# A change to a kernel

A Trainium2 kernel in raw Bass. Each change is traced through the code before it is run; then its result is given, and at the end why.

## The inputs

From the reference program:

~~~python
D_MODEL = 1024
BATCH = 1
SEQ = 1024
DEPTH = 1
DEC_BATCH = 1
DEC_SEQ = 32
PAST_LEN = 2048
CHUNK = 64
Q_BLOCK = 128
EPS = 1e-6
SB_HEADS = 8
SB_DIM = 64
SB_W = SB_HEADS * SB_DIM
MLA_HEADS = 8
MLA_NOPE = 64
MLA_ROPE = 32
MLA_V = 64
Q_RANK = 384
KV_RANK = 256
ROPE_THETA = 10000.0
MLA_W = MLA_HEADS * MLA_V
MIX_W = SB_W + MLA_W
SPLITS = (SB_W, 2 * SB_W, 3 * SB_W, 3 * SB_W + Q_RANK, 3 * SB_W + Q_RANK + KV_RANK)
IN_COLS = 3 * SB_W + Q_RANK + KV_RANK + MLA_ROPE
N_GROUPS = 4
EXP_PER_GROUP = 8
N_EXPERTS = N_GROUPS * EXP_PER_GROUP
TOP_K = 2
D_EXPERT = 256
kernel_name = 'streaming_hybrid_sb_mla_hmoe'
_drawn_inputs = setup_inputs
def setup_inputs(seed: int = 0) -> dict:
    key = jax.random.key(seed)
    ks = iter(jax.random.split(key, 48))
    f32 = jnp.float32
    def nrm(shape, scale=1.0):
        return jax.random.normal(next(ks), shape, f32) * scale
    def gain(n):
        return 1.0 + nrm((DEPTH, n), 0.05)
    D = D_MODEL
    return {
        'x_prompt': nrm((BATCH, SEQ, D)),
        'x_sample': nrm((DEC_BATCH, DEC_SEQ, D)),
        'cache_sb_k': nrm((DEPTH, DEC_BATCH, PAST_LEN, SB_HEADS, SB_DIM)),
        'cache_sb_v': nrm((DEPTH, DEC_BATCH, PAST_LEN, SB_HEADS, SB_DIM)),
        'cache_mla_ckv': nrm((DEPTH, DEC_BATCH, PAST_LEN, KV_RANK)),
        'cache_mla_kpe': nrm((DEPTH, DEC_BATCH, PAST_LEN, MLA_ROPE)),
        'c_prompt': nrm((BATCH, D)),
        'c_sample': nrm((DEC_BATCH, D)),
        'w_ada': nrm((DEPTH, D, 6 * D), 0.5 * D ** -0.5),
        'b_ada': nrm((DEPTH, 6 * D), 0.02),
        'g_mix': gain(D),
        'w_in': nrm((DEPTH, D, IN_COLS), D ** -0.5),
        'g_sb_q': gain(SB_DIM),
        'g_sb_k': gain(SB_DIM),
        'g_qa': gain(Q_RANK),
        'w_qb': nrm((DEPTH, Q_RANK, MLA_HEADS * (MLA_NOPE + MLA_ROPE)), Q_RANK ** -0.5),
        'g_kva': gain(KV_RANK),
        'w_kvb': nrm((DEPTH, KV_RANK, MLA_HEADS * (MLA_NOPE + MLA_V)), KV_RANK ** -0.5),
        'g_mq_nope': gain(MLA_NOPE),
        'g_mk_nope': gain(MLA_NOPE),
        'g_mq_pe': gain(MLA_ROPE),
        'g_mk_pe': gain(MLA_ROPE),
        'w_out': nrm((DEPTH, MIX_W, D), MIX_W ** -0.5),
        'g_ffn': gain(D),
        'w_rg': nrm((DEPTH, D, N_GROUPS), D ** -0.5),
        'b_rg': nrm((DEPTH, N_GROUPS), 0.01),
        'w_re': nrm((DEPTH, D, N_EXPERTS), D ** -0.5),
        'b_re': nrm((DEPTH, N_EXPERTS), 0.01),
        'w_gate': nrm((DEPTH, N_EXPERTS, D, D_EXPERT), D ** -0.5),
        'w_up': nrm((DEPTH, N_EXPERTS, D, D_EXPERT), D ** -0.5),
        'w_down': nrm((DEPTH, N_EXPERTS, D_EXPERT, D), D_EXPERT ** -0.5),
    }
def setup_inputs(seed=0):
    import zlib
    import numpy as np
    out = dict(_drawn_inputs(seed))
    spreads = {}
    factors = {'cache_sb_k': 5.928,
     'cache_mla_ckv': 5.691,
     'cache_mla_kpe': 8.0,
     'g_sb_q': 8.0,
     'g_qa': 8.0,
     'w_qb': 2.675,
     'g_mq_nope': 8.0,
     'g_mk_nope': 8.0,
     'g_mq_pe': 8.0,
     'g_ffn': 3.109,
     'b_rg': 8.0,
     'b_re': 8.0}
    for name, (base, spread) in spreads.items():
        noise = np.random.default_rng([zlib.crc32(name.encode()), seed]).standard_normal(out[name].shape)
        drawn = base * np.exp(spread * noise) if base else spread * noise
        out[name] = __import__('jax').numpy.asarray(drawn.astype(out[name].dtype))
    for name, factor in factors.items():
        out[name] = (out[name] * factor).astype(out[name].dtype)
    return out
~~~

## The kernel

This version passes the check below. Parts that the changes do not touch are left out, as marked.

~~~python
from contextlib import ExitStack
import numpy as np
import concourse.bass as bass
from concourse import mybir
F32 = mybir.dt.float32
BF16 = mybir.dt.bfloat16
U32 = mybir.dt.uint32
I32 = mybir.dt.int32
ALU = mybir.AluOpType
ACT = mybir.ActivationFunctionType
AX = mybir.AxisListType
P = 128
D = 1024
KD = D // P
SEQ, DEC, PAST = 1024, 32, 2048
PT = SEQ // P
NT = PT + 1
TOK = SEQ + DEC
# ... lines 19 to 26 left out
NG, EPG, NE, DE = 4, 8, 32, 256
SB_SCALE = SBD ** -0.5
MLA_SCALE = MK ** -0.5
PTILES = PAST // P
# ... lines 31 to 36 stand in the diff
               ("g_mk_pe", ROPE), ("g_kva", KR), ("g_qa", QR), ("b_rg", NG), ("b_re", NE)):
    ROWS[_n] = (_at, _at + _w)
    _at += _w
ROWW = _at
W_IN_PARTS = ((3 * SBW, INC), (0, SBW), (SBW, 2 * SBW), (2 * SBW, 3 * SBW))
VEC = {"b_ada": (0, 48), "g_mix": (48, 56), "g_ffn": (56, 64), "c_prompt": (64, 72), "c_sample": (72, 80)}
class Steps:
    def __init__(self, engine, sem):
        self.engine, self.sem, self.base, self.n, self.total = engine, sem, 0, 0, 0
    def __call__(self, ins):
        ins.then_inc(self.sem, 1)
        self.n += 1
        self.engine.wait_ge(self.sem, self.base + self.n)
    def enter(self, turn, per):
        self.base, self.n, self.per = self.total + turn * per, 0, per
    def leave(self, turns):
        assert self.n == self.per, (self.n, self.per)
        self.total += turns * self.per
        self.base, self.n = self.total, 0
    def straight(self):
        self.total += self.n
        self.base, self.n = self.total, 0
class Memory:
    def __init__(self, nc, stack):
        self.nc, self.stack = nc, stack
    def sb(self, name, shape, dt=F32):
        t = self.stack.enter_context(self.nc.sbuf_tensor(name, shape, dt))
        return t
    def ps(self, name, shape, dt=F32):
        return self.stack.enter_context(self.nc.psum_tensor(name, shape, dt))
    def sems(self, names):
        made = [self.nc.alloc_semaphore(n) for n in names.split()]
        USED.extend(made)
        return made
# ... lines 71 to 75 left out
def phase_a(nc, io, g):
    with ExitStack() as stack:
# ... lines 78 to 83 left out
        sig = m.sb("sig", [P, 16])
# ... lines 85 to 102 left out
        def _(sp):
# ... lines 104 to 118 left out
        def _(pool):
            step = Steps(pool, pool_step)
            step(nc.gpsimd.memset(g.ident[:], 0.0))
            step(nc.gpsimd.affine_select(out=g.ident[:], in_=g.ident[:], compare_op=ALU.not_equal, fill=1.0,
                                         base=0, pattern=[[-1, P]], channel_multiplier=1))
# ... lines 124 to 212 left out
def phase_b(nc, io, g):
    with ExitStack() as stack:
        m = Memory(nc, stack)
        x, x_in = g.x, g.x_in
        hT = m.sb("b_hT", [P, KD, P])
# ... lines 218 to 235 left out
        TA, TB, X = (m.ps(n, [P, 512]) for n in ("b_TA", "b_TB", "b_X"))
# ... lines 237 to 245 left out
        row = {n: g.rows[:, a:b] for n, (a, b) in ROWS.items()}
# ... lines 247 to 250 left out
        def tiles(engine, body, steps=None):
# ... lines 252 to 279 left out
            def body(i):
                T = width(i)
                if not last(i):
                    sp.wait_ge(ht_mm, i + 1)
                    if last(i + 1):
                        sp.dma_start(x[0:DEC, :], io["x_sample"]).then_inc(x_in, 16)
                    else:
                        sp.dma_start(x[:], io["x_prompt"][bass.ds((i + 1) * P, P), :]).then_inc(x_in, 16)
                sp.wait_ge(kpe_done, i + 1)
                sp.dma_start(out("o_ckv", i), ckv[0:T, :]).then_inc(st_ckv, 16)
                sp.dma_start(out("o_kpe", i), kpe[0:T, ROPE:2 * ROPE]).then_inc(st_kpe, 16)
                if not (isinstance(i, int) and i == 0):
                    queries_out(i - 1)
                sp.wait_ge(qk_norm, i + 1)
                sp.dma_start(out("o_k", i), qk[0:T, SBH:, :].rearrange("p h d -> p (h d)")).then_inc(st_k, 16)
                sp.wait_ge(v_evac, i + 1)
                sp.dma_start(out("o_v", i), g.v_sb[0:T, i, :]).then_inc(st_v, 16)
# ... lines 297 to 303 left out
            def transposes(dst, src, w, n, T, sem, wait):
                for s, v in wait:
                    pe.wait_ge(s, v)
                for j in range(n):
                    end = nc.tensor.transpose(dst[0:w, j * P:j * P + T], src(j), g.ident[0:T, 0:T])
                end.then_inc(sem, 1)
# ... lines 310 to 648 left out
        S, M = (m.ps(n, [P, 512]) for n in ("c_S", "c_M"))
# ... lines 650 to 662 left out
        def tiles(engine, parts, steps=None, per=0):
            def step(j, b):
                for lag, part in parts:
                    if not isinstance(j, int) or 0 <= 2 * j + b - lag < PTILES:
                        part(j * 2 + (b - lag), (b - lag) % 2, j + (b - lag) // 2)
# ... lines 668 to 680 left out
        def later(t, than=0):
            return not isinstance(t, int) or t > than
# ... lines 683 to 700 left out
            def body(t, b, n):
                rows = bass.ds(t * P, P)
                if later(t, 1):
                    sp.wait_ge(t1b, t - 1)
                sp.dma_start(cc[:, b], io["cache_mla_ckv"][rows, :]).then_inc(cc_in[b], 16)
                if later(t, 1):
                    sp.wait_ge(kn_done, t - 1)
                sp.dma_start(pc[:, b], io["cache_mla_kpe"][rows, :]).then_inc(pc_in[b], 16)
                sp.dma_start(v_s[:, bass.ds(t, 1), :], io["cache_sb_v"][rows, :].unsqueeze(1)).then_inc(v_in, 16)
                if later(t, 1):
                    sp.wait_ge(sum_mm, t - 1)
                sp.dma_start(wa[:, b], w_ada[:, :, bass.ds(8 * ACOLS + t * ACOLS, ACOLS)]).then_inc(wa_in[b], 16)
                if later(t, 1):
                    sp.wait_ge(t1a, t - 1)
                sp.dma_start(kc[:, b], io["cache_sb_k"][rows, :]).then_inc(kc_in[b], 16)
# ... lines 716 to 985 left out
            def shares(a):
                nc.vector.tensor_tensor(z[:, a, :], stick[:, a, 1:], stick[:, a, 0:SKEYS], ALU.subtract
                                        ).then_inc(prob, 1)
# ... lines 989 to 1037 left out
def phase_e(nc, io, g):
    with ExitStack() as stack:
# ... lines 1040 to 1092 left out
        def _(pool):
# ... lines 1094 to 1105 left out
            def scale(n):
                t, p = UNITS[n]
                W = (t + 1) * P
# ... lines 1109 to 1189 left out
            def products(n):
                t, p = UNITS[n]
                pe.wait_ge(ts_out, before(n + 1))
                pe.wait_ge(dv_done, t + 1)
                if n:
                    pe.wait_ge(os_out, n)
                product(n, OS, uT, g.v_sb).then_inc(pvs_mm, 1)
                pe.wait_ge(tm_out, before(n + 1))
                if n:
                    pe.wait_ge(om_out, n)
                product(n, OM, wT, g.v_m).then_inc(pvm_mm, 1)
# ... lines 1201 to 1263 left out
        def _(dve):
# ... lines 1265 to 1283 left out
            def shares(n):
                dve.wait_ge(exp_done, 2 * n + 2)
                if n >= 2:
                    dve.wait_ge(scaled, 2 * n - 2)
                nc.vector.reciprocal(sm[:, n % 2, 4:6], sm[:, n % 2, 2:4]).then_inc(rec_done, 1)
# ... lines 1289 to 1302 left out
def phase_fr(nc, io, g):
    with ExitStack() as stack:
# ... lines 1305 to 1308 left out
        rows = m.sb("f_rows", [P, 3, 2, D])
# ... lines 1310 to 1323 left out
        idx = m.sb("f_idx", [P, NE])
        rev = m.sb("f_rev", [P, NE])
        first_row = m.sb("f_first_row", [P, NE])
        lg = m.sb("f_lg", [P, NG + NE])
        top = m.sb("f_top", [P, 2, 6])
        eq = m.sb("f_eq", [P, NE])
        og = m.sb("f_og", [P, NG])
        ex = m.sb("f_ex", [P, 2, NG])
        masked = m.sb("f_masked", [P, NE])
        pick = m.sb("f_pick", [P, 2, 2, NE])
        both = m.sb("f_both", [P, 2, NE])
        cum = m.sb("f_cum", [P, NT + 1, NE])
        at = m.sb("f_at", [P, 2])
        dest = m.sb("f_dest", [P, 2, 2], U32)
# ... lines 1338 to 1344 stand in the diff
        K = m.ps("f_K", [P, 512])
        w_in = m.sems("f_w_in0 f_w_in1")
        x_in = m.sems("f_x_in0 f_x_in1")
        st_x2 = m.sems("f_st_x0 f_st_x1")
# ... lines 1349 to 1358 stand in the diff
            i = ORDER[n]
            return i, DEC if i == PT else P, int(i == PT)
        SPREADS = [(rows[:, 0, 0, :], g.modT[:, 16:24, 0]), (rows[:, 1, 0, :], g.scale_m[:, :, 0]),
                   (rows[:, 2, 0, :], g.modT[:, 24:32, 0]), (rows[:, 0, 1, :], g.modT[:, 16:24, 1]),
                   (rows[:, 1, 1, :], g.scale_m[:, :, 1]), (rows[:, 2, 1, :], g.modT[:, 24:32, 1]),
                   (g.gate_m[:, 0, :], g.modT[:, 40:48, 0]), (g.gate_m[:, 1, :], g.modT[:, 40:48, 1])]
        BANKS = [C[0], C[1], B]
        @block.sync
        def _(sp):
            w_out = io["w_out"].rearrange("(k p) n -> p k n", p=P)
            def rows_in(n):
                i, T, side = tile(n)
                if n >= 2:
                    sp.wait_ge(x2_done, n - 1)
                src = io["x_sample"] if side else io["x_prompt"][i * P:(i + 1) * P, :]
                sp.dma_start(xr[0:T, n % 2], src).then_inc(x_in[n % 2], 16)
            sp.dma_start(o[:], g.o_dram[SEQ:TOK, :]).then_inc(o_in, 16)
# ... lines 1376 to 1381 left out
            sp.wait_ge(pad_done, 1)
            sp.dma_start(g.list_dram.rearrange("(p n) o -> p n o", p=P), pad[:]).then_inc(z_out, 16)
            sp.wait_ge(z0, 1)
            sp.dma_start(io["y"][TOK:TOK + 112, :], zero[0:112]).then_inc(zero_in, 16)
            sp.dma_start(io["y"][TOK + 112:TOK + P, :], zero[112:P]).then_inc(zero_in, 16)
            for n in range(NT):
                i, T, side = tile(n)
# ... lines 1389 to 1401 left out
        def _(pool):
# ... lines 1403 to 1409 left out
            for n in range(NT):
                i, T, side = tile(n)
                pool.wait_ge(dest_done, n + 1)
                for k in range(2):
                    nc.gpsimd.indirect_dma_start(
                        out=g.list_dram[:, :],
                        out_offset=bass.IndirectOffsetOnAxis(ap=dest[0:T, n % 2, k:k + 1], axis=0),
# ... lines 1417 to 1420 left out
        def _(pe):
            def spread(s):
                _, col = SPREADS[s]
# ... lines 1424 to 1435 left out
            def project(n, c, ks):
                i, T, side = tile(n)
# ... lines 1438 to 1441 left out
            def sample_projected(n):
                pe.wait_ge(oT_done, 1)
                for k in range(KD):
                    for j in range(4):
                        r = j * DEC
                        end = nc.tensor.matmul(C[n % 2][r:r + DEC, 0:256], lhsT=oT[:, k, :],
                                               rhs=wo[:, k, j * 256:(j + 1) * 256], start=k == 0, stop=k == KD - 1,
                                               tile_position=(0, r))
                return end
            def turned(n):
                i, T, side = tile(n)
# ... lines 1453 to 1461 left out
            def routed(n):
                i, T, side = tile(n)
# ... lines 1464 to 1472 left out
            def ranked(n):
                i, T, side = tile(n)
                pe.wait_ge(both_done, n + 1)
                if n:
                    pe.wait_ge(dest_done, n)
# ... lines 1478 to 1480 left out
                nc.tensor.matmul(K[0:T, 0:NE], lhsT=g.ones[:, 0:T], rhs=cum[:, n, :], start=False, stop=True
                                 ).then_inc(rank_mm, 1)
# ... lines 1483 to 1487 left out
            for n in range(NT + 2):
                if n < NT:
                    i, T, side = tile(n)
# ... lines 1491 to 1506 left out
                if 1 <= n <= NT:
                    turned(n - 1)
                if n < NT and not side:
                    project(n, 1, range(4, KD)).then_inc(pr_mm, 1)
                if 1 <= n <= NT:
# ... lines 1512 to 1519 stand in the diff
                act.wait_ge(row_mm, s + 1)
                nc.scalar.activation(SPREADS[s][0], BANKS[s % 3][:], ACT.Copy).then_inc(row_act, 1)
            def sample_out():
                act.wait_ge(oT_mm, 1)
                nc.scalar.activation(oT[:], K[:, 0:KD * DEC].rearrange("p (k t) -> p k t", t=DEC), ACT.Copy
                                     ).then_inc(oT_done, 1)
            def h2_out(n):
                i, T, side = tile(n)
# ... lines 1528 to 1530 left out
                else:
                    act.wait_ge(zero_in, 32)
                nc.scalar.activation(h2T[:, :, 0:T], B[:].rearrange("p (k t) -> p k t", t=P)[:, :, 0:T], ACT.Copy
                                     ).then_inc(h2T_done, 1)
            def norm(n):
                i, T, side = tile(n)
# ... lines 1537 to 1544 left out
            def exponents(n):
                i, T, side = tile(n)
# ... lines 1547 to 1566 left out
        def _(dve):
# ... lines 1568 to 1572 left out
            def constants():
                dve.wait_ge(pool_step, 1)
                step(V.tensor_scalar(rown[:], rown[:], P - 1, None, ALU.bitwise_and))
                step(V.tensor_scalar(rowf[:], rown[:], float(PAD), None, ALU.add))
                step(V.memset(pad[:].bitcast(F32), 0.0))
                V.tensor_copy(pad[:, :, 0], rowf[:]).then_inc(pad_done, 1)
                dve.wait_ge(pool_step, 4)
                step(V.tensor_copy(idx[:], i32[:]))
                step(V.tensor_scalar(rev[:], idx[:], -1.0, float(NE), ALU.mult, ALU.add))
# ... lines 1582 to 1587 stand in the diff
                dve.wait_ge(pr_mm, n + 1)
                if n >= 2:
                    dve.wait_ge(st_x2[b], 16 * (n // 2))
                if side:
# ... lines 1592 to 1598 left out
                V.tensor_tensor(x2[0:T, b], x2[0:T, b], xr[0:T, b], ALU.add).then_inc(x2_done, 1)
            def normed(n):
                i, T, side = tile(n)
# ... lines 1602 to 1609 left out
                V.tensor_tensor(h2[0:T], h2[0:T], rows[0:T, 2, side, :], ALU.add).then_inc(h2_done, 1)
# ... lines 1611 to 1615 left out
            def picked(n):
                i, T, side = tile(n)
# ... lines 1618 to 1621 left out
                V.tensor_tensor(lg[0:T], R[0:T, 0:NG + NE], bias[0:T], ALU.add).then_inc(lg_done, 1)
# ... lines 1623 to 1635 left out
                V.tensor_reduce(top[0:T, b, 4:5], masked[0:T], AX.X, ALU.max).then_inc(diff, 1)
# ... lines 1637 to 1641 left out
                V.tensor_tensor(cum[0:T, n + 1, :], cum[0:T, n, :], both[0:T, b], ALU.add).then_inc(both_done, 1)
            def placed(n):
                i, T, side = tile(n)
# ... lines 1645 to 1651 left out
                dve.wait_ge(rank_mm, n + 1)
# ... lines 1653 to 1657 left out
                V.tensor_copy(dest[0:T, b, :], at[0:T]).then_inc(dest_done, 1)
# ... lines 1659 to 1663 left out
            for n in range(NT + 2):
# ... lines 1665 to 1668 left out
                    normed(n)
                if 1 <= n <= NT:
                    picked(n - 1)
# ... lines 1672 to 1792 stand in the diff
                sp.wait_ge(l_free, n + 1)
                load_gate_up(nc, io, g, sp, e, 0, l_w)
# ... lines 1795 to 1912 stand in the diff
                dve.wait_ge(l_sig, n + 1)
# ... lines 1914 to 1926 stand in the diff
INPUTS = ("x_prompt", "x_sample", "cache_sb_k", "cache_sb_v", "cache_mla_ckv", "cache_mla_kpe", "c_prompt",
          "c_sample", "w_ada", "b_ada", "g_mix", "w_in", "g_sb_q", "g_sb_k", "g_qa", "w_qb", "g_kva", "w_kvb",
          "g_mq_nope", "g_mk_nope", "g_mq_pe", "g_mk_pe", "w_out", "g_ffn", "w_rg", "b_rg", "w_re", "b_re",
          "w_gate", "w_up", "w_down")
def program(nc, io):
    USED.clear()
    g = Shared()
    with ExitStack() as stack:
# ... lines 1935 to 1939 left out
        g.list_dram = nc.dram_tensor("list_dram", [NE * REGION, 2], U32, kind="Internal").ap()
        g.qm_dram = nc.dram_tensor("qm_dram", [MH, MK, TOK], F32, kind="Internal").ap()
        g.ident = m.sb("ident", [P, P])
# ... lines 1943 to 1946 left out
        g.ones = m.sb("ones", [P, P])
        g.eps = m.sb("eps", [P, 1])
        g.rows = m.sb("rows", [P, ROWW])
# ... lines 1950 to 1956 left out
        g.w_in_loaded = m.sems("w_lat_loaded w_q_loaded w_k_loaded w_v_loaded")
        g.w_qb_loaded, g.w_kvb_loaded, g.rope_loaded = m.sems("w_qb_loaded w_kvb_loaded rope_loaded")
        with ExitStack() as keys:
# ... lines 1960 to 1965 left out
            with ExitStack() as weights:
# ... lines 1967 to 1971 left out
                g.x_in, = m.sems("x_in")
# ... lines 1973 to 1975 left out
            mixed = ExitStack()
            g.oT = mixed.enter_context(nc.sbuf_tensor("oT", [P, KD, SEQ], F32, side="right"))
            phase_e(nc, io, g)
# ... lines 1979 to 1999 stand in the diff
    pos = np.zeros(NT * P, np.float32)
    pos[:SEQ] = np.arange(SEQ)
    pos[SEQ:TOK] = PAST + np.arange(DEC)
# ... lines 2003 to 2014 left out
    arrays, io = {}, {}
# ... lines 2016 to 2019 left out
        io[name] = nc.dram_tensor(name, a.shape, mybir.dt.from_np(a.dtype), kind="ExternalInput").ap()
# ... lines 2021 to 2026 left out
    for name, shape, _ in outs:
        io[name] = nc.dram_tensor(name, shape, F32, kind="ExternalOutput").ap()
# ... lines 2029 to 2033 left out
        np.asarray(r.results[0][name]).reshape(shape) for name, _, shape in outs)
~~~

## The check

Each version is built for the chip and then run in the instruction-level simulator with its race detector on. The run must end, and the outputs must be finite and agree with the reference within bounds. A version can fail by a data race, a semaphore race, a deadlock, NaN or inf, wrong values, a read of memory that it has not written, or a refusal by the build. The simulator fills memory that was never written with NaN and refuses most reads of bytes that still belong to an earlier tile.

## Change 1, to the kernel above

~~~diff
--- before.py
+++ after.py
@@ -31,6 +31,7 @@
 SKEYS = PAST + DEC
 REGION = 9 * P
 PAD = TOK
+FIXED, SINGLE = 2, 20
 ROWS = {}
 _at = 0
 for _n, _w in (("g_sb_q", SBD), ("g_sb_k", SBD), ("g_mq_nope", NOPE), ("g_mk_nope", NOPE), ("g_mq_pe", ROPE),
@@ -1338,7 +1339,16 @@
         soft = m.sb("f_soft", [P, 2, 3])
         pair = m.sb("f_pair", [P, NT, 2, 2], U32)
         count = m.sb("f_count", [P, NE])
-        cmax = m.sb("f_cmax", [P, 1])
+        cmax = m.sb("f_cmax", [1, 1])
+        key = m.sb("f_key", [P, NE])
+        own = m.sb("f_own", [NE, 1])
+        rank = m.sb("f_rank", [NE, 1])
+        free = m.sb("f_free", [NE, 1])
+        base = m.sb("f_base", [NE, 1])
+        spot = m.sb("f_spot", [NE, NE])
+        keyi = m.sb("f_keyi", [1, NE], I32)
+        orderf = m.sb("f_orderf", [1, NE])
+        taken = m.sb("f_taken", [1, NE])
         C = [m.ps(f"f_C{b}", [P, D]) for b in range(2)]
         B = m.ps("f_B", [P, D])
         R = m.ps("f_R", [P, 512])
@@ -1349,10 +1359,10 @@
         listed = m.sems("f_listed0 f_listed1")
         (r_in, o_in, z0, z_out, row_mm, row_act, row_dve, oT_mm, oT_done, pr_mm, x2_done, ssq, rms, h2_done,
          h2T_mm, h2T_done, rt_mm, lg_done, diff, soft_done, both_done, rank_mm, dest_done, st_h2, dve_step,
-         pool_step, pad_done, zero_in) = m.sems(
+         pool_step, pad_done, zero_in, sorted_done) = m.sems(
             "f_r_in f_o_in f_z0 f_z_out f_row_mm f_row_act f_row_dve f_oT_mm f_oT_done f_pr_mm f_x2_done f_ssq "
             "f_rms f_h2_done f_h2T_mm f_h2T_done f_rt_mm f_lg_done f_diff f_soft_done f_both_done f_rank_mm "
-            "f_dest_done f_st_h2 f_dve_step f_pool_step f_pad_done f_zero_in")
+            "f_dest_done f_st_h2 f_dve_step f_pool_step f_pad_done f_zero_in f_sorted_done")
         block = stack.enter_context(nc.Block())
         bias = g.rows[:, ROWS["b_rg"][0]:ROWS["b_re"][1]]
         def tile(n):
@@ -1512,8 +1522,10 @@
                     routed(n - 1)
                 if n >= 2:
                     ranked(n - 2)
-            pe.wait_ge(dest_done, NT)
-            nc.tensor.matmul(K[:, 0:NE], lhsT=g.ones[:], rhs=cum[:, NT, :], start=True, stop=True).then_inc(rank_mm, 1)
+            nc.tensor.matmul(K[:, 2 * NE:3 * NE], lhsT=g.ones[:], rhs=cum[:, NT, :], start=True, stop=True
+                             ).then_inc(rank_mm, 1)
+            pe.wait_ge(sorted_done, 1)
+            nc.tensor.matmul(K[0:1, 3 * NE:4 * NE], lhsT=own[:], rhs=spot[:], start=True, stop=True).then_inc(rank_mm, 1)
         @block.scalar
         def _(act):
             def spread_out(s):
@@ -1582,6 +1594,10 @@
                 step(V.tensor_scalar(first_row[:], idx[:], float(REGION), None, ALU.mult))
                 step(V.memset(cum[:, 0, :], 0.0))
                 step(V.tensor_copy(cum[0:1, 0, :], first_row[0:1, :]))
+                step(V.tensor_scalar(free[:], pair[0:NE, 0, 0, 0:1], float(FIXED), None, ALU.is_ge))
+                step(V.tensor_scalar(base[:], pair[0:NE, 0, 0, 0:1], float(FIXED), None, ALU.min))
+                step(V.memset(taken[:, 0:SINGLE], float(P)))
+                step(V.memset(taken[:, SINGLE:], float(P // 2)))
             def residual(n):
                 i, T, side = tile(n)
                 b = n % 2
@@ -1672,121 +1688,161 @@
                 if n >= NT:
                     placed(n - 2)
             dve.wait_ge(rank_mm, NT + 1)
-            step(V.tensor_tensor(count[:], K[:, 0:NE], first_row[:], ALU.subtract))
-            step(V.tensor_copy(g.count[:], count[:]))
-            step(V.tensor_reduce(cmax[:], count[:], AX.X, ALU.max))
-            step(V.tensor_copy(g.longest[:], cmax[:]))
+            step(V.tensor_tensor(count[:], K[:, 2 * NE:3 * NE], first_row[:], ALU.subtract))
+            step(V.scalar_tensor_tensor(key[:], count[:], float(NE), idx[:], ALU.mult, ALU.add))
+            step(V.tensor_tensor(eq[0:NE], key[0:NE], g.ident[0:NE, 0:NE], ALU.mult))
+            step(V.tensor_reduce(own[:], eq[0:NE], AX.X, ALU.add))
+            step(V.tensor_scalar(eq[0:NE, FIXED:], key[0:NE, FIXED:], own[:], None, ALU.is_gt))
+            step(V.tensor_reduce(rank[:], eq[0:NE, FIXED:], AX.X, ALU.add))
+            step(V.tensor_scalar(rank[:], rank[:], free[:], base[:], ALU.mult, ALU.add))
+            V.tensor_scalar(spot[:], idx[0:NE], rank[:], None, ALU.is_equal).then_inc(sorted_done, 1)
+            dve.wait_ge(rank_mm, NT + 2)
+            step(V.tensor_copy(keyi[:], K[0:1, 3 * NE:4 * NE]))
+            step(V.tensor_scalar(g.order[:], keyi[:], NE - 1, None, ALU.bitwise_and))
+            step(V.tensor_copy(orderf[:], g.order[:]))
+            step(V.tensor_tensor(orderf[:], K[0:1, 3 * NE:4 * NE], orderf[:], ALU.subtract))
+            step(V.tensor_scalar(g.count[:], orderf[:], 1.0 / NE, None, ALU.mult))
+            step(V.scalar_tensor_tensor(orderf[:], orderf[:], 1.0 / NE, taken[:], ALU.mult, ALU.subtract))
+            step(V.tensor_reduce(cmax[:], orderf[:], AX.X, ALU.max))
+            step(V.tensor_scalar(g.longest[:], cmax[:], 0.0, None, ALU.max))
 def load_gate_up(nc, io, g, engine, e, b, sem):
-    engine.dma_start(g.w_gate[b][:], io["w_gate"][e].rearrange("(p k) n -> p k n", p=P)).then_inc(sem, 16)
-    engine.dma_start(g.w_up[b][:], io["w_up"][e].rearrange("(p k) n -> p k n", p=P)).then_inc(sem, 16)
+    engine.dma_start(g.w_gu[b][:, 0], io["w_gate"][e].rearrange("(p k) n -> p k n", p=P)).then_inc(sem, 16)
+    engine.dma_start(g.w_gu[b][:, 1], io["w_up"][e].rearrange("(p k) n -> p k n", p=P)).then_inc(sem, 16)
 def load_down(nc, io, g, engine, e, b, sem):
     engine.dma_start(g.w_down[b][:], io["w_down"][e].rearrange("(p k) n -> p k n", p=P)).then_inc(sem, 16)
+def expert_blocks():
+    blocks = [(r,) for r in range(FIXED)]
+    single, paired = list(range(FIXED, SINGLE)), list(range(SINGLE, NE))
+    n = len(paired) // 2
+    for i in range(n):
+        blocks += [(r,) for r in single[i * len(single) // n:(i + 1) * len(single) // n]]
+        blocks.insert(len(blocks) - 1, tuple(paired[2 * i:2 * i + 2]))
+    return blocks
 def phase_g(nc, io, g):
     with ExitStack() as stack:
         m = Memory(nc, stack)
         FT = DE // P
-        TURN = 4
-        wg, wu, wd = g.w_gate, g.w_up, g.w_down
-        ix = [m.sb(f"g_ix{r}", [P, 2], U32) for r in range(TURN)]
-        sl = [m.sb(f"g_sl{b}", [P, 2], U32) for b in range(2)]
-        xg = m.sb("g_xg", [P, TURN, D])
+        HALF = P // 2
+        ROWSETS = 4
+        blocks = expert_blocks()
+        NB = len(blocks)
+        order = [(b, h) for b in range(NB) for h in range(len(blocks[b]))]
+        place = {bh: q for q, bh in enumerate(order)}
+        scatters_ahead = [sum(len(x) for x in blocks[:b]) for b in range(NB + 1)]
+        wgu, wd = g.w_gu, g.w_down
+        SLOTS = len(wgu)
+        li = [m.sb(f"g_li{b}", [P, 2], U32) for b in range(NB)]
+        second = {b: m.sb(f"g_li{b}_second", [HALF, 2], U32) for b in range(NB) if len(blocks[b]) > 1}
+        l_li = m.sb("g_l_li", [P, 2], U32)
+        xg = m.sb("g_xg", [P, ROWSETS, D])
         xT = m.sb("g_xT", [P, KD, P])
-        sig = m.sb("g_sig", [P, FT, P])
-        side = m.sb("g_side", [P, 2, 2])
+        sig = m.sb("g_sig", [P, DE])
+        side = m.sb("g_side", [P, 2])
         share = m.sb("g_share", [P, D])
-        hid = m.sb("g_hid", [P, 2, FT, P])
+        hid = m.sb("g_hid", [P, DE])
+        hT = m.sb("g_hT", [P, 2, FT, P])
         y = m.sb("g_y", [P, 2, D])
         X = m.ps("g_X", [P, D])
-        GU = [m.ps(f"g_GU{b}", [P, 2 * FT, P]) for b in range(2)]
+        GU = m.ps("g_GU", [P, 2 * DE])
+        H = m.ps("g_H", [P, 512])
         Y = [m.ps(f"g_Y{b}", [P, D]) for b in range(2)]
-        xT_mm, xT_done, gu_mm, sig_done, hid_done, dn_mm, y_done, st_y, dve_step, started, cleared, l_side = m.sems(
-            "g_xT_mm g_xT_done g_gu_mm g_sig_done g_hid_done g_dn_mm g_y_done g_st_y g_dve_step g_started g_cleared l_side")
-        sl_in = m.sems("g_sl0 g_sl1")
+        xT_mm, xT_done, gu_mm, sig_done, hid_done, hT_mm, hT_done, dn_mm, y_done, st_y, dve_step, cleared, l_side = m.sems(
+            "g_xT_mm g_xT_done g_gu_mm g_sig_done g_hid_done g_hT_mm g_hT_done g_dn_mm g_y_done g_st_y g_dve_step "
+            "g_cleared l_side")
         wgu_in, wd_in = g.wgu_in, g.wd_in
-        ix_in = m.sems("g_ix_in0 g_ix_in1 g_ix_in2 g_ix_in3")
-        xg_in = m.sems("g_xg_in0 g_xg_in1 g_xg_in2 g_xg_in3")
-        (l_free, l_w, l_ix, l_xg, l_xT_mm, l_xT, l_gu, l_sig, l_hid, l_dn, l_y, l_st, l_step) = m.sems(
-            "l_free l_w l_ix l_xg l_xT_mm l_xT l_gu l_sig l_hid l_dn l_y l_st l_step")
+        li_in = [m.sems(f"g_li_in{b}")[0] for b in range(NB)]
+        xg_in = m.sems(" ".join(f"g_xg_in{r}" for r in range(ROWSETS)))
+        (l_free, l_w, l_ix, l_xg, l_xT_mm, l_xT, l_gu, l_sig, l_hid, l_hT_mm, l_hT, l_dn, l_y, l_st, l_step) = m.sems(
+            "l_free l_w l_ix l_xg l_xT_mm l_xT l_gu l_sig l_hid l_hT_mm l_hT l_dn l_y l_st l_step")
         block = stack.enter_context(nc.Block())
-        def experts(engine, parts, steps=None, per=0):
-            def step(j, r):
-                for lag, part in parts:
-                    if r >= lag:
-                        part(j * TURN + (r - lag), j, r - lag)
-                    elif not (isinstance(j, int) and j == 0):
-                        part(j * TURN + (r - lag), j - 1, r - lag + TURN)
-            for r in range(TURN):
-                step(0, r)
-            if steps:
-                steps.straight()
-            with engine.Fori(1, NE // TURN) as j:
-                if steps:
-                    steps.enter(j - 1, per)
-                for r in range(TURN):
-                    step(j, r)
-            if steps:
-                steps.leave(NE // TURN - 1)
-            for e in range(NE, NE + max(lag for lag, _ in parts)):
-                for lag, part in parts:
-                    if e - lag < NE:
-                        part(e - lag, (e - lag) // TURN, (e - lag) % TURN)
-        def later(e, than=0):
-            return not isinstance(e, int) or e > than
-        def use(j, r):
-            return j * (TURN // 2) + r // 2
-        def long_lists(engine, body):
+        def long_lists(engine, body, with_expert=False):
             longest = engine.value_load(g.longest[0:1, 0:1], min_val=0, max_val=TOK)
             done = engine.alloc_register("done")
             engine.reg_mov(done, 0)
-            with engine.If(longest > P):
-                with engine.Fori(0, NE) as e:
-                    count = engine.value_load(g.count[0:1, bass.ds(e, 1)], min_val=0, max_val=TOK)
-                    with engine.Fori(1, REGION // P) as r:
-                        with engine.If(count > r * P):
-                            body(e, r * P, engine.snap(done))
-                            engine.reg_add(done, done, 1)
-        def scatter(pool, b, sem):
-            nc.gpsimd.indirect_dma_start(out=io["y"][:, :], in_=y[:, b, :], in_offset=None,
-                                         out_offset=bass.IndirectOffsetOnAxis(ap=sl[b][:, 0:1], axis=0),
+            with engine.If(longest > 0):
+                for first, end, taken in ((0, SINGLE, P), (SINGLE, NE, HALF)):
+                    with engine.Fori(first, end) as r:
+                        count = engine.value_load(g.count[0:1, bass.ds(r, 1)], min_val=0, max_val=TOK)
+                        e = None
+                        if with_expert:
+                            e = engine.value_load(g.order[0:1, bass.ds(r, 1)], min_val=0, max_val=NE - 1)
+                        with engine.Fori(0, (TOK - taken + P - 1) // P) as n:
+                            with engine.If(count > n * P + taken):
+                                body(e, n * P + taken, engine.snap(done))
+                                engine.reg_add(done, done, 1)
+        def scatter(rows, li, sem):
+            nc.gpsimd.indirect_dma_start(out=io["y"][:, :], in_=rows, in_offset=None,
+                                         out_offset=bass.IndirectOffsetOnAxis(ap=li[:, 0:1], axis=0),
                                          compute_op=ALU.add).then_inc(sem, 16)
-        def gather(pool, r, sem):
+        def gather(r, li, sem):
             nc.gpsimd.indirect_dma_start(out=xg[:, r, :], out_offset=None, in_=g.h2_dram[:, :],
-                                         in_offset=bass.IndirectOffsetOnAxis(ap=ix[r][:, 0:1], axis=0),
+                                         in_offset=bass.IndirectOffsetOnAxis(ap=li[:, 0:1], axis=0),
                                          bounds_check=TOK - 1, oob_is_err=False).then_inc(sem, 16)
         def transposes(r):
             rows = xg[:, r, :].rearrange("p (c k) -> p k c", k=KD)
             for k in range(KD):
                 end = nc.tensor.transpose(X[:, k * P:(k + 1) * P], rows[:, k, :], g.ident[:])
             return end
-        def gate_up(b, r):
-            for f in range(2 * FT):
-                w = (wg, wu)[f // FT]
-                for k in range(KD):
-                    end = nc.tensor.matmul(GU[b][:, f, :], lhsT=w[r][:, k, :].rearrange("p (c h) -> p h c", h=FT)[:, f % FT, :],
-                                           rhs=xT[:, k, :], start=k == 0, stop=k == KD - 1)
+        def gate_up(slots):
+            n = P // len(slots)
+            for k in range(KD):
+                for h, s in enumerate(slots):
+                    end = nc.tensor.matmul(GU[h * n:h * n + n, :], lhsT=xT[:, k, h * n:h * n + n], rhs=wgu[s][:, :, k, :],
+                                           start=k == 0, stop=k == KD - 1, tile_position=(0, h * n))
             return end
-        def down(b, r):
+        def hid_transposes():
+            cols = hid[:].rearrange("p (c k) -> p k c", k=FT)
+            for k in range(FT):
+                end = nc.tensor.transpose(H[:, k * P:(k + 1) * P], cols[:, k, :], g.ident[:])
+            return end
+        def down(b, slots):
+            n = P // len(slots)
             for c in range(2):
                 for k in range(FT):
-                    end = nc.tensor.matmul(Y[b][:, c * 512:(c + 1) * 512], lhsT=hid[:, b, k, :],
-                                           rhs=wd[r][:, k, c * 512:(c + 1) * 512], start=k == 0, stop=k == FT - 1)
+                    for h, s in enumerate(slots):
+                        end = nc.tensor.matmul(Y[b][h * n:h * n + n, c * 512:(c + 1) * 512], lhsT=hT[:, b, k, h * n:h * n + n],
+                                               rhs=wd[s][:, k, c * 512:(c + 1) * 512], start=k == 0, stop=k == FT - 1,
+                                               tile_position=(0, h * n))
             return end
+        def lists(b):
+            return 16 if b not in second else 48
+        def slots_of(b):
+            return [place[b, h] % SLOTS for h in range(len(blocks[b]))]
         @block.sync
         def _(sp):
-            def list_in(e, j, r):
-                if later(e, TURN - 1):
-                    sp.wait_ge(xg_in[r], j * 16)
-                sp.dma_start(ix[r][:], g.list_dram[bass.ds(e * REGION, P), :]).then_inc(ix_in[r], 16)
-            def weights(e, j, r):
-                if not later(e, 1):
-                    return
-                if later(e, TURN - 1):
-                    sp.wait_ge(gu_mm, e - (TURN - 1))
-                load_gate_up(nc, io, g, sp, e, r, wgu_in[r])
-                if later(e, TURN - 1):
-                    sp.wait_ge(dn_mm, e - (TURN - 1))
-                load_down(nc, io, g, sp, e, r, wd_in[r])
-            experts(sp, ((0, list_in), (0, weights)))
+            experts = {r: r for r in range(FIXED)}
+            def expert(r):
+                if r not in experts:
+                    experts[r] = sp.value_load(g.order[0:1, r:r + 1], min_val=0, max_val=NE - 1)
+                return experts[r]
+            def list_in(b):
+                n = P // len(blocks[b])
+                for h, r in enumerate(blocks[b]):
+                    sp.dma_start(li[b][h * n:h * n + n, :], g.list_dram[bass.ds(expert(r) * REGION, n), :]
+                                 ).then_inc(li_in[b], 16)
+                    if h:
+                        sp.dma_start(second[b][:], g.list_dram[bass.ds(expert(r) * REGION, n), :]).then_inc(li_in[b], 16)
+            def weights(q):
+                b, h = order[q]
+                s = q % SLOTS
+                if q >= SLOTS:
+                    sp.wait_ge(gu_mm, order[q - SLOTS][0] + 1)
+                load_gate_up(nc, io, g, sp, expert(blocks[b][h]), s, wgu_in[s])
+                if q >= SLOTS:
+                    sp.wait_ge(dn_mm, order[q - SLOTS][0] + 1)
+                load_down(nc, io, g, sp, expert(blocks[b][h]), s, wd_in[s])
+            for b in range(FIXED):
+                list_in(b)
+            for q in range(FIXED, SLOTS):
+                b, h = order[q]
+                if h == 0:
+                    list_in(b)
+                weights(q)
+            for q in range(SLOTS, NE):
+                b, h = order[q]
+                if h == 0:
+                    list_in(b)
+                weights(q)
             sp.wait_ge(st_y, 16 * NE)
             sp.sem_inc(l_free, 1)
             def long_body(e, row, n):
@@ -1795,118 +1851,151 @@
                 load_down(nc, io, g, sp, e, 0, l_w)
                 sp.wait_ge(l_st, n * 16 + 16)
                 sp.sem_inc(l_free, 1)
-            long_lists(sp, long_body)
+            long_lists(sp, long_body, True)
         @block.gpsimd
         def _(pool):
-            def rows_in(e, j, r):
-                pool.wait_ge(ix_in[r], j * 16 + 16)
-                if later(e, TURN - 1):
-                    pool.wait_ge(xT_mm, e - (TURN - 1))
+            def rows_in(b):
+                pool.wait_ge(li_in[b], lists(b))
+                if b >= ROWSETS:
+                    pool.wait_ge(xT_mm, b - ROWSETS + 1)
                 else:
-                    pool.wait_ge(cleared, r + 1)
-                pool.sem_inc(started, 1)
-                gather(pool, r, xg_in[r])
-            def results_out(e, j, r):
-                pool.wait_ge(y_done, e + 1)
-                if later(e):
-                    pool.wait_ge(st_y, e * 16)
-                pool.sem_inc(started, 1)
-                scatter(pool, r % 2, st_y)
-            for r in range(TURN):
+                    pool.wait_ge(cleared, b + 1)
+                gather(b % ROWSETS, li[b], xg_in[b % ROWSETS])
+            def results_out(b):
+                pool.wait_ge(y_done, b + 1)
+                if b:
+                    pool.wait_ge(st_y, 16 * scatters_ahead[b])
+                if b not in second:
+                    scatter(y[:, b % 2, :], li[b], st_y)
+                    return
+                scatter(y[0:HALF, b % 2, :], li[b][0:HALF], st_y)
+                pool.wait_ge(st_y, 16 * scatters_ahead[b] + 16)
+                scatter(y[HALF:, b % 2, :], second[b], st_y)
+            for r in range(ROWSETS):
                 nc.gpsimd.memset(xg[:, r, :], 0.0).then_inc(cleared, 1)
-            experts(pool, ((0, rows_in), (3, results_out)))
+            for s in range(NB + ROWSETS):
+                if s < NB:
+                    rows_in(s)
+                if s >= ROWSETS:
+                    results_out(s - ROWSETS)
             def long_body(e, row, n):
                 pool.wait_ge(l_free, n + 1)
-                pool.sem_inc(started, 1)
-                nc.gpsimd.dma_start(ix[0][:], g.list_dram[bass.ds(e * REGION + row, P), :]).then_inc(l_ix, 16)
-                nc.gpsimd.dma_start(sl[0][:], g.list_dram[bass.ds(e * REGION + row, P), :]).then_inc(l_ix, 16)
-                pool.wait_ge(l_ix, n * 32 + 32)
-                pool.sem_inc(started, 1)
-                gather(pool, 0, l_xg)
+                nc.gpsimd.dma_start(l_li[:], g.list_dram[bass.ds(e * REGION + row, P), :]).then_inc(l_ix, 16)
+                pool.wait_ge(l_ix, n * 16 + 16)
+                gather(0, l_li, l_xg)
                 pool.wait_ge(l_y, n + 1)
-                pool.sem_inc(started, 1)
-                scatter(pool, 0, l_st)
-            long_lists(pool, long_body)
+                scatter(y[:, 0, :], l_li, l_st)
+            long_lists(pool, long_body, True)
         @block.tensor
         def _(pe):
-            def rows_turned(e, j, r):
-                pe.wait_ge(xg_in[r], j * 16 + 16)
-                if later(e):
-                    pe.wait_ge(xT_done, e)
-                transposes(r).then_inc(xT_mm, 1)
-            def first_products(e, j, r):
-                pe.wait_ge(wgu_in[r], j * 32 + 32)
-                pe.wait_ge(xT_done, e + 1)
-                if later(e, 1):
-                    pe.wait_ge(hid_done, e - 1)
-                gate_up(r % 2, r).then_inc(gu_mm, 1)
-            def second_products(e, j, r):
-                pe.wait_ge(wd_in[r], j * 16 + 16)
-                pe.wait_ge(hid_done, e + 1)
-                if later(e, 1):
-                    pe.wait_ge(y_done, e - 1)
-                down(r % 2, r).then_inc(dn_mm, 1)
-            experts(pe, ((1, first_products), (0, rows_turned), (2, second_products)))
+            def first_products(b):
+                for h in range(len(blocks[b])):
+                    q = place[b, h]
+                    pe.wait_ge(wgu_in[q % SLOTS], 32 * (q // SLOTS) + 32)
+                pe.wait_ge(xT_done, b + 1)
+                if b:
+                    pe.wait_ge(hid_done, b)
+                gate_up(slots_of(b)).then_inc(gu_mm, 1)
+            def rows_turned(b):
+                pe.wait_ge(xg_in[b % ROWSETS], 16 * (b // ROWSETS) + 16)
+                if b:
+                    pe.wait_ge(xT_done, b)
+                transposes(b % ROWSETS).then_inc(xT_mm, 1)
+            def second_products(b):
+                for h in range(len(blocks[b])):
+                    q = place[b, h]
+                    pe.wait_ge(wd_in[q % SLOTS], 16 * (q // SLOTS) + 16)
+                pe.wait_ge(hT_done, b + 1)
+                if b >= 2:
+                    pe.wait_ge(y_done, b - 1)
+                down(b % 2, slots_of(b)).then_inc(dn_mm, 1)
+            def hidden_turned(b):
+                pe.wait_ge(hid_done, b + 1)
+                if b:
+                    pe.wait_ge(hT_done, b)
+                hid_transposes().then_inc(hT_mm, 1)
+            for s in range(NB + 2):
+                if 1 <= s <= NB:
+                    first_products(s - 1)
+                if s < NB:
+                    rows_turned(s)
+                if s >= 2:
+                    second_products(s - 2)
+                if 1 <= s <= NB:
+                    hidden_turned(s - 1)
             def long_body(e, row, n):
                 pe.wait_ge(l_xg, n * 16 + 16)
                 transposes(0).then_inc(l_xT_mm, 1)
                 pe.wait_ge(l_xT, n + 1)
                 pe.wait_ge(l_w, n * 48 + 48)
-                gate_up(0, 0).then_inc(l_gu, 1)
+                gate_up([0]).then_inc(l_gu, 1)
                 pe.wait_ge(l_hid, n + 1)
-                down(0, 0).then_inc(l_dn, 1)
+                hid_transposes().then_inc(l_hT_mm, 1)
+                pe.wait_ge(l_hT, n + 1)
+                down(0, [0]).then_inc(l_dn, 1)
             long_lists(pe, long_body)
         @block.scalar
         def _(act):
-            def squash(b):
-                return nc.scalar.activation(sig[:], GU[b][:, 0:FT, :], ACT.Sigmoid)
-            def sigmoids(e, j, r):
-                act.wait_ge(gu_mm, e + 1)
-                if later(e):
-                    act.wait_ge(hid_done, e)
-                squash(r % 2).then_inc(sig_done, 1)
-            def places(e, j, r):
-                if later(e, 1):
-                    act.wait_ge(st_y, (e - 1) * 16)
-                act.dma_start(sl[r % 2][:], g.list_dram[bass.ds(e * REGION, P), :]).then_inc(sl_in[r % 2], 16)
-            experts(act, ((0, sigmoids), (1, places)))
+            def squash():
+                return nc.scalar.activation(sig[:], GU[:, 0:DE], ACT.Sigmoid)
+            def hidden_out(b):
+                return nc.scalar.activation(hT[:, b], H[:, 0:FT * P].rearrange("p (k t) -> p k t", t=P), ACT.Copy)
+            for b in range(NB):
+                act.wait_ge(gu_mm, b + 1)
+                if b:
+                    act.wait_ge(hid_done, b)
+                squash().then_inc(sig_done, 1)
+                act.wait_ge(hT_mm, b + 1)
+                if b >= 2:
+                    act.wait_ge(dn_mm, b - 1)
+                hidden_out(b % 2).then_inc(hT_done, 1)
             def long_body(e, row, n):
                 act.wait_ge(l_gu, n + 1)
-                squash(0).then_inc(l_sig, 1)
+                squash().then_inc(l_sig, 1)
+                act.wait_ge(l_hT_mm, n + 1)
+                hidden_out(0).then_inc(l_hT, 1)
             long_lists(act, long_body)
         @block.vector
         def _(dve):
             step = Steps(dve, dve_step)
             def rows_out():
                 return nc.vector.tensor_copy(xT[:], X[:].rearrange("p (k t) -> p k t", t=P))
-            def gated(b, mark):
-                mark(nc.vector.tensor_tensor(sig[:], GU[b][:, 0:FT, :], sig[:], ALU.mult))
-                return nc.vector.tensor_tensor(hid[:, b], GU[b][:, FT:, :], sig[:], ALU.mult)
-            def rows_turned(e, j, r):
-                dve.wait_ge(xT_mm, e + 1)
-                if later(e):
-                    dve.wait_ge(gu_mm, e)
+            def gated(mark):
+                mark(nc.vector.tensor_tensor(sig[:], GU[:, 0:DE], sig[:], ALU.mult))
+                return nc.vector.tensor_tensor(hid[:], GU[:, DE:], sig[:], ALU.mult)
+            def rows_turned(b):
+                dve.wait_ge(xT_mm, b + 1)
+                if b:
+                    dve.wait_ge(gu_mm, b)
                 rows_out().then_inc(xT_done, 1)
-            def shares(b, mark):
-                mark(nc.vector.tensor_scalar(side[:, b, 0:1], sl[b][:, 0:1], float(SEQ), None, ALU.is_lt))
-                mark(nc.vector.tensor_scalar(side[:, b, 1:2], sl[b][:, 0:1], float(SEQ), None, ALU.is_ge))
-                mark(nc.vector.tensor_scalar(share[:], g.gate_m[:, 0, :], side[:, b, 0:1], None, ALU.mult))
-                mark(nc.vector.scalar_tensor_tensor(share[:], g.gate_m[:, 1, :], side[:, b, 1:2], share[:],
+            def shares(li, mark):
+                mark(nc.vector.tensor_scalar(side[:, 0:1], li[:, 0:1], float(SEQ), None, ALU.is_lt))
+                mark(nc.vector.tensor_scalar(side[:, 1:2], li[:, 0:1], float(SEQ), None, ALU.is_ge))
+                mark(nc.vector.tensor_scalar(share[:], g.gate_m[:, 0, :], side[:, 0:1], None, ALU.mult))
+                mark(nc.vector.scalar_tensor_tensor(share[:], g.gate_m[:, 1, :], side[:, 1:2], share[:],
                                                     ALU.mult, ALU.add))
-            def weighted(b):
-                return nc.vector.scalar_tensor_tensor(y[:, b, :], Y[b][:], sl[b][:, 1:2].bitcast(F32), share[:],
+            def weighted(b, li):
+                return nc.vector.scalar_tensor_tensor(y[:, b, :], Y[b][:], li[:, 1:2].bitcast(F32), share[:],
                                                       ALU.mult, ALU.mult)
-            def results(e, j, r):
-                dve.wait_ge(sl_in[r % 2], use(j, r) * 16 + 16)
-                shares(r % 2, step)
-                dve.wait_ge(dn_mm, e + 1)
-                weighted(r % 2).then_inc(y_done, 1)
-            def products(e, j, r):
-                dve.wait_ge(sig_done, e + 1)
-                if later(e, 1):
-                    dve.wait_ge(dn_mm, e - 1)
-                gated(r % 2, step).then_inc(hid_done, 1)
-            experts(dve, ((0, rows_turned), (1, products), (2, results)), step, 5 * TURN)
+            def results(b):
+                dve.wait_ge(li_in[b], lists(b))
+                shares(li[b], step)
+                dve.wait_ge(dn_mm, b + 1)
+                if b >= 2:
+                    dve.wait_ge(st_y, 16 * scatters_ahead[b - 1])
+                weighted(b % 2, li[b]).then_inc(y_done, 1)
+            def products(b):
+                dve.wait_ge(sig_done, b + 1)
+                if b:
+                    dve.wait_ge(hT_mm, b)
+                gated(step).then_inc(hid_done, 1)
+            for s in range(NB + 2):
+                if 1 <= s <= NB:
+                    products(s - 1)
+                if s < NB:
+                    rows_turned(s)
+                if s >= 2:
+                    results(s - 2)
             def long_body(e, row, n):
                 dve.wait_ge(l_xT_mm, n + 1)
                 rows_out().then_inc(l_xT, 1)
@@ -1914,13 +2003,13 @@
                 def mark(ins):
                     ins.then_inc(l_step, 1)
                     dve.wait_ge(l_step, n + 1)
-                gated(0, mark).then_inc(l_hid, 1)
-                dve.wait_ge(l_ix, n * 32 + 32)
+                gated(mark).then_inc(l_hid, 1)
+                dve.wait_ge(l_ix, n * 16 + 16)
                 sides = Steps(dve, l_side)
                 sides.enter(n, 4)
-                shares(0, sides)
+                shares(l_li, sides)
                 dve.wait_ge(l_dn, n + 1)
-                weighted(0).then_inc(l_y, 1)
+                weighted(0, l_li).then_inc(l_y, 1)
             long_lists(dve, long_body)
 class Shared:
     pass
@@ -1979,21 +2068,21 @@
         retire_semaphores(nc)
         m = Memory(nc, stack)
         g.gate_m = m.sb("gate_m", [P, 2, D])
-        g.count = m.sb("count", [P, NE], I32)
-        g.longest = m.sb("longest", [P, 1], I32)
-        g.wgu_in = m.sems("wgu_in0 wgu_in1 wgu_in2 wgu_in3")
-        g.wd_in = m.sems("wd_in0 wd_in1 wd_in2 wd_in3")
-        g.w_gate, g.w_up, g.w_down = [], [], []
+        g.count = m.sb("count", [1, NE], I32)
+        g.order = m.sb("order", [1, NE], I32)
+        g.longest = m.sb("longest", [1, 1], I32)
+        g.wgu_in = m.sems("wgu_in0 wgu_in1 wgu_in2 wgu_in3 wgu_in4 wgu_in5")
+        g.wd_in = m.sems("wd_in0 wd_in1 wd_in2 wd_in3 wd_in4 wd_in5")
+        g.w_gu, g.w_down = [], []
         def weight_slot(b):
-            g.w_gate.append(m.sb(f"w_gate{b}", [P, KD, DE]))
-            g.w_up.append(m.sb(f"w_up{b}", [P, KD, DE]))
+            g.w_gu.append(m.sb(f"w_gu{b}", [P, 2, KD, DE]))
             g.w_down.append(m.sb(f"w_down{b}", [P, DE // P, D]))
-        weight_slot(0)
-        weight_slot(1)
+        for b in range(FIXED):
+            weight_slot(b)
         phase_fr(nc, io, g)
         mixed.close()
-        weight_slot(2)
-        weight_slot(3)
+        for b in range(FIXED, 6):
+            weight_slot(b)
         phase_g(nc, io, g)
 def rope_table():
     inv = np.float32(10000.0) ** (-np.arange(0, ROPE, 2, dtype=np.float32) / np.float32(ROPE))
~~~

### Trace

1. Hunks in order.
   - Constants: `FIXED, SINGLE = 2, 20`.
   - `phase_fr` buffers: `cmax` shrinks; `key, own, rank, free, base, spot, keyi, orderf, taken` and `sorted_done` are added.
   - PE tail: `pe.wait_ge(dest_done, NT)` goes; the count matmul moves to `K[:, 2 * NE:3 * NE]`; a matmul into `K[0:1, 3 * NE:4 * NE]` is added.
   - DVE: constants and tail now sort experts by count into `g.order`, `g.count`, `g.longest`.
   - Loaders: gate and up merge into `w_gu`.
   - `phase_g`: static blocks, six weight slots, paired experts at 64 rows, new PSUM `GU`, `H`, `hT`, per-block lists.
   - `program`: `g.count [1, NE]`, `g.order`, six slots.

2. Sort arithmetic. `key = count*32 + idx`, and `own` is its diagonal. `rank` counts larger keys among columns 2 to 31. With `free` = (p >= 2) and `base` = min(p, 2), experts 0 and 1 get ranks 0 and 1, and the rest get 2 to 31. Keys are distinct, so `spot` is a permutation. The largest key is 1056*32+31 = 33823, below 2^24. `keyi & 31` recovers the expert, and (key - order)/32 is the count, exactly. `free` and `base` read `pair[0:NE, 0, 0, 0:1]`; its writer is in lines left out, so that read cannot be checked. Each DVE step waits for the one before it. Two pointer scalars in one instruction are both F32, and each instruction has at most one PSUM input.

3. Blocks. (0),(1), then six times: two singles, a pair, a single. That gives 2+18+6 = 26 blocks and 32 `order` entries. `scatters_ahead[26]` = 32, so `sp.wait_ge(st_y, 16 * NE)` = 512 is reached.

4. SBUF in `phase_g`. Six slots of 16384+8192 make 147456 bytes. `xg` 16384, `xT` 4096, `sig` 1024, `share` 4096, `hid` 1024, `hT` 2048 and `y` 8192 make 36864. `gate_m` 8192, ident and ones 1024 and rows 3984 follow. That is 197520, plus lists of about 1 KiB if padded. The usable space is about 212992. Hidden globals cannot be summed, but the margin is about 14 KB. PSUM: X 2, GU 1, H 1, Y 4 = 8 banks.

5. Weight slots. q=0 and 1 were preloaded; q=2 to 5 need no wait. q=6 waits `gu_mm >= 1`, then `dn_mm >= 1`, and the PE waits 32*(6//6)+32 = 64. Could SP wait in a cycle? `dn_mm` for block b' follows `first_products(b'+1)` and `rows_turned(b'+2)`. With b' holding entry q-6, block b'+1 ends by q-3, and b'+2 starts by q-2 and is listed there. Both precede q, so no cycle forms. At the tail the loop ends at q=31.

6. PE, ACT, DVE trips. s=0: only `rows_turned(0)`. s=1: products 0 after `xT_done` 1, rows 1, hidden 0 after `hid_done` 1. s=2: products 1 after `hid_done` 1, rows 2, down 0 after `hT_done` 1, hidden 1. GU is rewritten only after `hid_done`, which itself follows `sig_done`, so both readers are finished. H is rewritten after `hT_done`; `hT` slots after `dn_mm >= b-1`; `hid` after `hT_mm >= b`; `xT` after `gu_mm >= b`. At s=27 only `second_products(25)` remains, waiting `y_done >= 24`, which `results(23)` supplies. These close.

7. Is `y[:, b % 2]` overwritten during its scatter? `results(b)` waits `st_y >= 16 * scatters_ahead[b - 1]`, which covers blocks through b-2. Pool issues scatters one at a time behind `st_y`, the half pair included, so no different increment can satisfy a wait.

8. Lists. A pair issues three DMAs, and `lists(b)` = 48 asks for all of them. Each block has its own list tile and semaphore. `xg` slot b%4 is refilled after `xT_mm >= b - 3`; the memsets before the first gathers are covered by `cleared`.

9. Pairs in the array. `GU[0:64]` and `GU[64:128]` use column tiles 0 and 64 in different quadrants. The Trainium skill's PSUM page makes the zero region bank by quadrant, so the interleaved `start` flags do not clear each other. `d = p*8+k` and `d = p*2+k` agree between the transposes and the weight layouts.

10. Long lists. For taken=128, n runs to 7 and rows 1024 to 1151 end at REGION 1152. For taken=64, rows 960 to 1087 fit. `l_li` is the sole list, and `l_ix` rises 16 a turn, matching both waits.

11. Registers: `sp` keeps up to 30 `value_load` results. The Trainium skill does not say how many registers exist; this stays open.

12. The removed wait. The last `ranked(NT-1)` ends with `K[0:T, 0:NE] ... .then_inc(rank_mm, 1)`, bringing `rank_mm` to NT = 9. DVE `placed(8)` passes `dve.wait_ge(rank_mm, n + 1)` = 9, and its K reads fall before `V.tensor_copy(dest...)` signals `dest_done` 9. The exact reading line is left out, but `ranked` waits `dest_done, n` before rewriting K, which marks that span as the reader. On PE the next instruction is now the count matmul into `K[:, 2 * NE:3 * NE]`, with no wait between.

13. Does anything else order them? The PE's last `dest_done` wait is for 8, from tile 7. `both_done` 9 comes from `picked(8)`, before `placed(8)`. The following `sorted_done` wait comes after the count matmul. So the matmul and the DVE read of tile 8's ranks are unordered.

14. Do different columns separate them? K is `[P, 512]` F32, 2048 bytes, one bank. Bytes 0 to 127 and 256 to 383 of each partition are disjoint, so values are safe; `start=True` clears bits, not data. The Trainium skill's PSUM page, however, says a TensorE write and a VectorE read in one bank and quadrant collide even at disjoint columns. The matmul writes all four quadrants, so it meets the read's quadrants. Column choice does not close this.

15. The second added matmul, into columns 96 to 127, follows `sorted_done`, after the DVE's count read has completed, and DVE waits `rank_mm >= 10+1` before reading. `NT + 2` = 11 matches 9+2.

16. Weighing: `phase_g` closes throughout. The one printed fault is the K bank, shared by the count matmul and the last `placed` read with no order. If the check judges only overlapping bytes, the version would pass; judged by bank, it should be reported as a data race in `phase_fr`, ahead of any later open point. The forecast is that bank conflict, with real uncertainty.

Verdict before the run: it fails with a data race (chance of passing: 45 in 100).

### Result

The version failed with a data race.

~~~text
PsumBankConflict: PSUM bank conflict (core 0): DVE READ(f_K) and the earlier PE WRITE(f_K) both use PSUM bank 7, partitions 0-31, and nothing orders them: the earlier instruction is PE instruction #3579 and engine DVE is only synchronized with PE instructions through #3578.
Prior Instruction I-6758 :  PE Matmult out=[dt.float32@f_K_set+64:[[512, 128], [1, 32]]] in=[dt.float32@f_cum_set+288:[[320, 128], [1, 32]], dt.float32@ones_set:[[128, 128], [1, 128]]] start_tensor_calc=True stop_tensor_calc=True tile_size=(128, 128) tile_position=(0, 0)  update:S[f_rank_mm]++1
Current Instruction I-7586 : DVE TensorTensor wait:S[f_rank_mm]>=9 out=[dt.float32@f_pick_set:[[128, 128], [1, 64]]] in=[dt.float32@f_pick_set:[[128, 128], [1, 64]], dt.float32@f_K_set:[[512, 128], [0, 2], [1, 32]]] op=AluOpType.mult  update:S[f_dve_step]++1
~~~

## Trying a fix

Steps 12 to 14 found this: PE #3579 is the count matmul at `f_K_set+64`, and the DVE TensorTensor waiting `S[f_rank_mm]>=9` reads columns 0 to 31 of the same bank 7. The deleted `pe.wait_ge(dest_done, NT)` must return before that matmul.

~~~diff
--- before.py
+++ after.py
@@ -1523,4 +1523,5 @@
                 if n >= 2:
                     ranked(n - 2)
+            pe.wait_ge(dest_done, NT)
             nc.tensor.matmul(K[:, 2 * NE:3 * NE], lhsT=g.ones[:], rhs=cum[:, NT, :], start=True, stop=True
                              ).then_inc(rank_mm, 1)
~~~

`dest_done` reaches 9 after the last ranks are read, and it needs nothing later from the PE than `rank_mm` 9, which `ranked(8)` has already supplied, so no cycle forms. The later K matmul stays behind `sorted_done`. No memory or semaphore is added. The remaining risk is a fault in `phase_g`, or in the unprinted writer of `pair`, that the bank conflict hid; the trace closes `phase_g`, so a pass is likely. Chance of passing: 84 in 100.

The patched version passed the check.

The run confirms that the restored wait removes the conflict and that no later fault shows in the simulator; the patched version was not run on a chip. It cures the fault by ordering the count matmul after the last `placed` read, and gives up only that possible overlap; the sort and the paired blocks stay. "must return" is too strong: any order after that read, or a bank free of other accesses then, would do. "the trace closes `phase_g`" is too strong as well: step 11 left the registers open.

## Why change 1 failed

The deciding rule is the check's conflict by PSUM bank and partitions, and the Trainium skill's PSUM page agrees: a TensorE write and a VectorE access in one bank and quadrant collide even at disjoint columns, with wrong reads and an error status. Before the change the deleted wait protected these lines, since `dest_done` 9 follows the read. A chip whose timings overlapped would be harmed.

The trace in hindsight. The forecast was right. Steps 12 to 14 decided it. Step 14 is false in "so values are safe": the PSUM page says colliding reads mostly return wrong data, even at disjoint columns. Step 12 rested on a left-out read line, which the message now supplies as I-7586. The doubt in step 16, whether the check judges by bytes or by bank, is settled: by bank. The `pair` writer of step 2 and the registers of step 11 raised no failure in the patched version in the simulator. Step 16 is false in "`phase_g` closes throughout", since step 11 left the register count there open. Step 1 lists `hT` with the PSUM tensors, but `m.sb` makes it an SBUF tensor, as step 4 counts it.

To carry over. When a wait is removed because a PSUM write moved to other columns, check whether another engine may still read or write that bank and quadrant; disjoint columns do not replace an order between the two.
